# Two-layer transformer trunk with attention, grouped mixture of experts, and gated projections

A Trainium2 kernel in Tile, and a series of changes to it. Each change is traced through the code, then its result is given.

The kernel runs two layers; each computes two attention branches, merges them, projects the result, routes tokens to 32 experts in pairs and adds a gated projection. Most weights arrive through `Stream` objects, which as a rule load a chunk into a fixed arena slot, copy a hi part into one of two `his` slots on ScalarE and write the remainder over the raw bytes. `mm3` then issues three matmuls per product: hi by hi, hi by lo and lo by hi. Arena slots are reused by placing new tensors at the same offset, so the code order of reads and overwrites decides what a slot holds. Tile supplies the semaphores and the slots of tagged tiles, while `issue_after` and `declare_no_dep` add or remove single ordering edges.

## The inputs

The reference program's inputs, by name, type and shape:

~~~text
x: float32 [1, 512, 1024]
p: float32 [2, 1, 512, 256]
positions: int32 [1, 512]
g_mix: float32 [2, 1024]
w_in: float32 [2, 1024, 5120]
lam_q1: float32 [2, 64]
lam_k1: float32 [2, 64]
lam_q2: float32 [2, 64]
lam_k2: float32 [2, 64]
g_subln: float32 [2, 128]
w_br_a: float32 [2, 512, 1024]
w_br_b: float32 [2, 512, 1024]
w_o: float32 [2, 1024, 1024]
g_ffn: float32 [2, 1024]
w_router_group: float32 [2, 1024, 4]
b_router_group: float32 [2, 4]
w_router_expert: float32 [2, 1024, 32]
b_router_expert: float32 [2, 32]
w_exp_gate: float32 [2, 32, 1024, 256]
w_exp_up: float32 [2, 32, 1024, 256]
w_exp_down: float32 [2, 32, 256, 1024]
g_ple: float32 [2, 1024]
w_ple: float32 [2, 256, 1024]
w_ple_gate: float32 [2, 1024, 1024]
g_final: float32 [1024]
~~~

## The kernel

This version passes the check below. Parts that the changes do not touch are left out, as marked.

~~~python
import math
from contextlib import ExitStack
import numpy as np
import concourse.bass as bass
import concourse.tile as tile
from concourse import mybir
from concourse.bass import ds
from concourse._compat import with_exitstack
F32 = mybir.dt.float32
F32R = mybir.dt.float32r
BF = mybir.dt.bfloat16
I32 = mybir.dt.int32
AF = mybir.ActivationFunctionType
OP = mybir.AluOpType
AX = mybir.AxisListType
PSUM = bass.MemoryType.PSUM
DRAM = bass.MemoryType.DRAM
L = 2
S = 512
D = 1024
NT = S // 128
KT = D // 128
EPS = 1e-6
NG = 4
EG = 8
NE = NG * EG
HID = 256
CAP = 112
NP = NE // 2
BIG = 1024.0
NEG = -1e30
INV_FREQ = [1.0, 0.1939227432012558, 0.03760603070259094, 0.007292664609849453,
            0.0014142135623842478, 0.00027424818836152554, 5.3182957344688475e-05,
            1.0313385246263351e-05]
PAIRED = [(0, 0), (0, 1), (1, 0), (1, 1), (0, 2), (1, 2), (0, 3), (1, 3)]
PARTS = [(0, 2), (2, 1), (3, 1)]
EXPERT_SLOTS = [0, 1, 2, 3, 11, 12, 15, 16, 10, 6, 5, 4, 17, 20, 18, 9]
EXTRA = (16,)
def parted(i):
    return i % 2 == 1 and i != 3 or i in EXTRA
def expert_slots():
    q, r = list(EXPERT_SLOTS), []
    for k in range(3 * NE):
        s = next(s for s in q if s != 20 or k % 3 == 1 and k >= 13 and not parted((k - 4) // 3))
        q.remove(s)
        q.append(s)
        r.append(s)
    return r
class Pair:
    def __init__(self, hi, lo):
        self.hi, self.lo = hi, lo
    def __getitem__(self, key):
        return Pair(self.hi[key], self.lo[key])
@with_exitstack
def trunk(ctx: ExitStack, tc: tile.TileContext, a, out):
    nc = tc.nc
    const = ctx.enter_context(tc.tile_pool(name="const", bufs=1))
    base = -(-nc.sbuf_base // 64) * 64
    nc.alloc_sbuf_tensor("arena", [128, 19 * 2048], F32, align_bytes=64)
    taken = [0]
    ps = ctx.enter_context(tc.tile_pool(name="ps", bufs=1, space=PSUM))
    dram = ctx.enter_context(tc.tile_pool(name="dram", bufs=1, space=DRAM))
    td = dram.tile([S, D], F32, name="td")
    xd = dram.tile([S, D], F32, name="xd")
    ybuf = dram.tile([NP * CAP, D], F32, name="ybuf")
    odd = [False]
    places = [None]
    def at(i, shape, dt, name):
        taken[0] += 1
        return nc.alloc_sbuf_tensor_at(f"{name}{taken[0]}", shape, dt, offset=base + int(i * 8192)).ap()
    def place(i):
        if odd[0] and i < 4:
            return i + 15
        return i - 15 if odd[0] and 14 < i < 19 else i
    def slot(i, shape, dt, name):
        if i == 20:
            return places[0].tile(shape, dt, name=name, tag="s20", bufs=1)
        return at(place(i), shape, dt, name)
    def p_proj():
        return ps.tile([128, 512], F32, name="proj", tag="proj", bufs=2)
    def p_z():
        return ps.tile([128, 512], F32, name="z", tag="z", bufs=4)
    def p_av():
        return ps.tile([128, 512], F32, name="av", tag="av", bufs=2)
    def mm3(o, lhs, rhs, start, stop, **kw):
        nc.tensor.matmul(o, lhs.hi, rhs.hi, start=start, stop=False, **kw)
        nc.tensor.matmul(o, lhs.hi, rhs.lo, start=False, stop=False, **kw)
        return nc.tensor.matmul(o, lhs.lo, rhs.hi, start=False, stop=stop, **kw)
    def mm(o, lhs, rhs, n):
        for k in range(n):
            mm3(o, lhs(k), rhs(k), k == 0, k == n - 1)
    def warm(n):
        p = p_z()
        for i in range(n):
            last = nc.tensor.matmul(p, onesb, onesb[:, None, :].to_broadcast([128, 4, 128]), start=True, stop=True)
        return last
    def f(ap):
        return ap.bitcast(F32)
    split_lo = [None]
    def split(src, dst, scale=None, eng=nc.vector):
        if scale is None:
            r = nc.scalar.activation(dst.hi, src, AF.Copy)
            split_lo[0] = eng.tensor_tensor(dst.lo, src, f(dst.hi), op=OP.subtract)
        else:
            r = nc.scalar.activation(dst.hi, src, AF.Copy, scale=scale)
            nc.vector.scalar_tensor_tensor(dst.lo, src, scale, f(dst.hi), op0=OP.mult, op1=OP.subtract)
        return r
    def sigmoid(dst, src):
        nc.scalar.activation(dst, src, AF.Abs)
        nc.scalar.activation(dst, dst, AF.Exp, scale=-1.0)
        nc.scalar.activation(dst, dst, AF.Ln, bias=1.0)
        nc.vector.scalar_tensor_tensor(dst, src, 0.0, dst, op0=OP.min, op1=OP.subtract)
        return nc.scalar.activation(dst, dst, AF.Exp)
    nc.scalar.preload_act_table_set("natural_log_exp_and_others")
    tmpc = ExitStack()
    temp = tmpc.enter_context(tc.tile_pool(name="temp", bufs=1, side="right"))
    ident = const.tile([128, 128], F32, name="ident")
# ... lines 118 to 120 left out
    identb = const.tile([128, 128], BF, name="identb")
    nc.vector.tensor_copy(identb, ident)
    scr = temp.tile([128, 128], F32, name="scr")
    nc.vector.memset(scr, -1.0)
    negones = const.tile([128, 128], F32R, name="negones")
    nc.vector.tensor_copy(negones, scr)
    scr2 = temp.tile([128, 128], F32, name="scr2")
    nc.gpsimd.affine_select(scr2, scr, pattern=[[-1, 128]], compare_op=OP.is_ge, fill=0.0,
                            base=0, channel_multiplier=1)
    negtri = const.tile([128, 128], F32R, name="negtri")
    nc.vector.tensor_copy(negtri, scr2)
    ones = temp.tile([128, 128], F32, name="ones")
    nc.vector.memset(ones, 1.0)
    onesb = const.tile([128, 128], BF, name="onesb")
    nc.vector.memset(onesb, 1.0)
    later = temp.tile([128, 128], F32, name="later")
    nc.gpsimd.affine_select(later, ones, pattern=[[1, 128]], compare_op=OP.is_gt, fill=0.0,
                            base=0, channel_multiplier=-1)
    laterb = const.tile([128, 128], BF, name="laterb")
    nc.vector.tensor_copy(laterb, later)
    nonesb = const.tile([128, 128], BF, name="nonesb")
    nc.vector.memset(nonesb, -1.0)
    nlaterb = const.tile([128, 128], BF, name="nlaterb")
    nc.vector.tensor_scalar(nlaterb, later, -1.0, None, op0=OP.mult)
    lastrow = const.tile([1, NE], BF, name="lastrow")
    nc.vector.memset(lastrow, 0.0)
    nc.vector.memset(lastrow[:, NP:], float(CAP - 1))
    maskb = const.tile([128, 128], BF, name="maskb")
    nc.vector.tensor_scalar(maskb, later, -1.0, -NEG, op0=OP.add, op1=OP.mult)
    qrow = const.tile([1, 128], BF, name="qrow")
    nc.vector.memset(qrow, 0.0)
    nc.vector.memset(qrow[:, :64], 1.0)
    krow = const.tile([1, 128], BF, name="krow")
    nc.vector.memset(krow, 0.0)
    nc.vector.memset(krow[:, 64:], NEG)
    zrow = const.tile([1, NT * (NG + NE)], BF, name="zrow")
    nc.vector.memset(zrow, 0.0)
    mhalf = const.tile([128, 1], F32, name="mhalf")
    nc.vector.memset(mhalf, -0.5)
    epsc = const.tile([128, 1], F32, name="epsc")
    nc.vector.memset(epsc, EPS)
    iota32 = const.tile([128, NE], F32, name="iota32")
    nc.gpsimd.iota(iota32, pattern=[[1, NE]], base=0, channel_multiplier=0,
                   allow_small_or_imprecise_dtypes=True)
    iotac = const.tile([128, NP], F32, name="iotac")
    nc.vector.tensor_scalar(iotac, iota32[:, :NP], float(CAP), None, op0=OP.mult)
    rown = const.tile([128, 1], F32, name="rown")
    nc.gpsimd.iota(rown, pattern=[[1, 1]], base=0, channel_multiplier=1, allow_small_or_imprecise_dtypes=True)
    iotarow = const.tile([128, CAP], F32, name="iotarow")
    nc.gpsimd.iota(iotarow, pattern=[[1, CAP]], base=0, channel_multiplier=0,
                   allow_small_or_imprecise_dtypes=True)
    tokm = const.tile([128, NT], F32, name="tokm")
    nc.gpsimd.iota(tokm, pattern=[[128, NT]], base=-int(BIG), channel_multiplier=1,
                   allow_small_or_imprecise_dtypes=True)
    sub = const.tile([128, L], F32, name="sub")
    rw = const.tile([128, KT, NG + NE], F32, name="rw")
    rb = const.tile([128, L, NG + NE], F32, name="rb")
    gb = const.tile([128, D], F32, name="gb")
    gcol = const.tile([128, 2, KT], F32, name="gcol")
    rs = const.tile([128, NT], F32, name="rs")
    cos = const.tile([128, NT, 8], F32, name="cos")
    sin = const.tile([128, NT, 8], F32, name="sin")
    def rotary(temp, after):
        posi = temp.tile([128, NT], I32, name="posi")
        nc.sync.dma_start(posi, a["pos"])
        with tc.issue_after(after.ins):
            angles(temp, posi)
    def angles(temp, posi):
        pos = temp.tile([128, NT], F32, name="pos")
        nc.vector.tensor_copy(pos, posi)
        ang = temp.tile([128, NT, 8], F32, name="ang")
        kk = temp.tile([128, NT, 8], F32, name="kk")
# ... lines 193 to 211 left out
    neglam = const.tile([128, L], F32, name="neglam")
    def lambdas():
        nc.sync.dma_start(rb, a["rb"])
        nc.sync.dma_start(sub, a["subln"])
        wide = npool.tile([128, D], F32, name="wide", tag="xs", bufs=2)
# ... lines 217 to 222 left out
        lsum = npool.tile([128, L, 2], F32, name="lsum")
# ... lines 224 to 231 left out
    npool = ctx.enter_context(tc.tile_pool(name="norm", bufs=1))
    normed = [None]
    def norm(src, gain):
        pool = npool
        ss = pool.tile([128, 1], F32, name="ss", tag="ss", bufs=4)
        xs = pool.tile([128, D], F32, name="xs", tag="xs", bufs=2)
        nc.scalar.activation(xs, src, AF.Square, accum_out=ss)
        r = pool.tile([128, 1], F32, name="r", tag="r", bufs=4)
        nc.scalar.activation(r, ss, AF.Ln, scale=1.0 / D, bias=epsc[:, 0:1])
        nc.scalar.activation(r, r, AF.Exp, scale=-0.5)
        normed[0] = nc.vector.scalar_tensor_tensor(xs, src, r, gain, op0=OP.mult, op1=OP.mult)
        return xs
    def transposed(xs):
        for h in range(2):
            p = p_z()
            for k in range(4):
                nc.tensor.transpose(p[:, k * 128:(k + 1) * 128], xs[:, (4 * h + k) * 128:(4 * h + k + 1) * 128],
                                    ident)
            yield h, p.rearrange("p (k n) -> p k n", k=4)
    class Halves:
        def __init__(self, s, name):
            self.t = [Pair(slot(s[h], [128, 4, 512], F32R, f"{name}h{h}"),
                           slot(s[2 + h], [128, 4, 512], F32R, f"{name}l{h}")) for h in range(2)]
        def __call__(self, k, n0=0, n1=512):
            return self.t[k // 4][:, k % 4, n0:n1]
    def turn_in(xs, hT, t):
        for h, p in transposed(xs):
            split(p, hT.t[h][:, :, t * 128:(t + 1) * 128])
    class Stream:
        def __init__(self, srcs, raws, his=(7, 8), pieces=1, first=(), eng=nc.vector, pool=(), depth=None):
            self.pool, self.pooled = pool, None
            self.eng = eng
            self.first = first
            self.srcs, self.raw, self.low, self.done, self.i = srcs, {}, {}, {}, 0
            self.raws, self.his, self.pieces = raws, his, pieces
            self.depth = depth or len(raws)
            self.nsplit = 0
        def load(self, i, eng=nc.sync):
            if i < len(self.srcs) and i not in self.raw:
                src, shape = self.srcs[i][:2]
                s = self.raws[i % len(self.raws)]
                self.raw[i] = slot(s, list(shape), F32, "raw")
                self.low[i] = None if s == 20 else slot(s, list(shape), F32R, "wlo")
                self.loaded = eng.dma_start(self.raw[i], src)
                if len(self.srcs[i]) > 2 and self.srcs[i][2] is not None:
                    gain = self.srcs[i][2][:, :, None].to_broadcast(list(shape))
                    nc.gpsimd.tensor_tensor(self.raw[i], self.raw[i], gain, op=OP.mult)
        def apart(self, r, lows, low):
            for o in lows:
                tc.declare_no_dep(r.ins, o.ins, reason="other bytes of the chunk")
                tc.declare_no_dep(low.ins, o.ins, reason="other bytes of the chunk")
            lows.append(low)
        def split(self, i, part=None, one=None):
            if part == "lo":
                w, raw = self.done[i], self.raw[i]
                n = raw.shape[1] // self.pieces
                lows = []
                for c in range(self.pieces):
                    c = slice(c * n, (c + 1) * n)
                    if one is None:
                        r = nc.gpsimd.tensor_tensor(w.lo[:, c], raw[:, c], f(w.hi[:, c]), op=OP.subtract)
                    else:
                        r = nc.vector.scalar_tensor_tensor(w.lo[:, c], raw[:, c], one, f(w.hi[:, c]),
                                                           op0=OP.mult, op1=OP.subtract)
                    self.apart(r, lows, r)
            elif i < len(self.srcs) and i not in self.done:
                self.load(i)
                shape = list(self.srcs[i][1])
                if len(self.srcs[i]) > 2 and self.srcs[i][2] is None:
                    self.done[i] = raw = self.raw[i]
                    if len(self.srcs[i]) > 3:
                        hi, lo = self.srcs[i][3](), self.low[i]
                        with tc.issue_after(self.hi.ins), tc.issue_after(self.lo.ins):
                            lows = []
                            for c in range(2):
                                h = nc.scalar.activation(hi[:, c], raw[:, c], AF.Copy)
                                eng = nc.gpsimd if (9, c) in self.pool else nc.vector
                                r = eng.tensor_tensor(lo[:, c], raw[:, c], f(hi[:, c]), op=OP.subtract)
                                self.apart(h, lows, r)
                                if eng is nc.gpsimd:
                                    self.pooled = r
                        self.done[i] = Pair(hi, lo)
                    return
                j = self.nsplit % len(self.his)
                self.nsplit += 1
                hi = self.first[i] if i < len(self.first) else self.his[j]
                w = Pair(slot(hi, shape, F32R, "whi"), self.low[i])
                n = max(1, shape[1] // (4 if i < len(self.first) else self.pieces))
                lows = []
                for c in range(shape[1] // n):
                    eng = nc.gpsimd if (i % 3, c) in self.pool else self.eng
                    c = slice(c * n, (c + 1) * n)
                    if part == "hi":
                        nc.scalar.activation(w.hi[:, c], self.raw[i][:, c], AF.Copy)
                    else:
                        self.hi = split(self.raw[i][:, c], w[:, c], eng=nc.vector if i < len(self.first) else eng)
                        self.lo = split_lo[0]
                        self.apart(self.hi, lows, self.lo)
                self.done[i] = w
        def get(self, ahead=1):
            self.i += 1
            for j in range(ahead + 1):
                self.split(self.i - 1 + j)
            return self.done[self.i - 1]
        def ahead(self, less=0, split=False):
            if split:
                for j in range(len(self.his) - less):
                    self.split(self.i + j)
            for i in range(self.i, min(self.i + self.depth, len(self.srcs))):
                s = [self.raws[j % len(self.raws)] for j in range(i + 1)]
                if s[-1] in s[self.i - less:-1]:
                    break
                self.load(i)
    streams = [Stream([(a["win"][l, c], (128, KT, 256)) for c in range(20)]
                      + [(a["wo"][l, c], (128, KT, 256)) for c in range(4)], (5, 4, 9), pieces=2, first=(17, 15), eng=nc.gpsimd)
               for l in range(L)]
    for l in range(L):
        std = (128, KT, 256)
        odd[0] = l % 2 == 1
        ws1 = streams[l]
        ws2 = Stream([(a["wple"][l], (128, 2, D))] + [(a["wpg"][l, c], std, gcol[:, 1]) for c in range(4)], (10, 6, 4, 9), pieces=4, first=(5,))
        if l == 0:
            hT = Halves([0, 1, 2, 3], "hT")
            first = ExitStack()
            wk = first.enter_context(tc.tile_pool(name="first", bufs=1))
            xt = [wk.tile([128, D], F32, name=f"xt{t}") for t in range(NT)]
# ... lines 358 to 365 left out
            first.close()
        work = ctx.enter_context(ExitStack())
        wk = work.enter_context(tc.tile_pool(name=f"att{l}", bufs=1))
        split_at = [None]
        ws_n = [0]
        def next_ws(dt=F32R):
            ws_n[0] += 1
            return at(10 + ws_n[0] % 2 / 2, [128, 2, 512], dt, "ws")
        def values(s, stacked=False):
            if stacked:
                v = [slot(s + i, [128, 2, 8, 128], F32R, "v") for i in range(2)]
            else:
                v = Pair(slot(s, [128, NT, 512], F32R, "vhi"), slot(s + 1, [128, NT, 512], F32R, "vlo"))
            ws = [ws1.get(), ws1.get(0)]
            for c, t in PAIRED:
                w = ws[c]
                p = (p_proj if c else p_av)()[:, :256]
                mm(p, lambda k: hT(k, t * 128, (t + 1) * 128), lambda k: w[:, k], KT)
                if stacked:
                    o = v[t // 2][:, t % 2, 4 * c:4 * c + 4]
                    split_at[0] = split(p.rearrange("p (h d) -> p h d", h=4), Pair(o[:, :, :64], o[:, :, 64:]))
                else:
                    split_at[0] = split(p, v[:, t, c * 256:(c + 1) * 256])
                if t == NT - 1:
                    ws1.ahead(1 - c, c == 0)
            return v
        class Stack:
            def __init__(self, i, kl):
                u = slot(17 + i % 2, [128, 4, 512], F32R, "qk")
                self.q, self.k, self.kl = (u[:, 0], u[:, 1]), (u[:, 2], u[:, 3]), kl
            def set_q(self, p):
                for b in range(2):
                    r, o = slice(64 * b, 64 * b + 64), slice(64 - 64 * b, 128 - 64 * b)
                    nc.scalar.activation(self.q[b][r], p[r], AF.Copy, scale=0.125)
                    nc.vector.scalar_tensor_tensor(self.q[b][o], p[r], 0.125, f(self.q[b][r]),
                                                   op0=OP.mult, op1=OP.subtract)
            def set_k(self, p):
                for b in range(2):
                    r, o = slice(64 * b, 64 * b + 64), slice(64 - 64 * b, 128 - 64 * b)
                    nc.scalar.activation(self.k[b][r], p[r], AF.Copy)
                    nc.vector.tensor_copy(self.k[b][o], self.k[b][r])
                    nc.vector.tensor_tensor(self.kl[r], p[r], f(self.k[b][r]), op=OP.subtract)
            def scores(self, o, b, left, right, keys_left):
                r = slice(64 * b, 64 * b + 64)
                for last in range(2):
                    kk, qq = (self.kl[r], self.q[b][r]) if last else (self.k[b], self.q[b])
                    x, y = (kk, qq) if keys_left else (qq, kk)
                    nc.tensor.matmul(o, x[:, left], y[:, right], start=not last, stop=False, skip_group_check=True)
        def sb_qk(i):
            u = Stack(i, kls[i % 2][:, i // 2])
            w = ws1.get()
            for j in range(2):
                p = p_proj()
                mm(p, lambda k: w[:, k, j * 128:(j + 1) * 128], lambda k: hT(k), KT)
                (u.set_k if j else u.set_q)(p)
            ws1.ahead()
            return u
        def sb_head(qk, v, yT, pair, b):
            r, o64 = slice(64 * b, 64 * b + 64), slice(64 - 64 * b, 128 - 64 * b)
            off = {3: 0, 2: 256, 1: 512, 0: 896}
            spb = wk.tile([128, 2, 1408], F32R, name="spb", tag="seq", bufs=2)
            nc.gpsimd.memset(f(spb[:, :, 0:128]), 0.0)
            av = p_av()
            for kb in range(NT - 1, -1, -1):
# ... lines 430 to 436 left out
                lt = wk.tile([128, 512], F32, name="lt", tag="lt", bufs=2)[:, :n - pad]
# ... lines 438 to 452 left out
                w = wk.tile([128, 512], F32, name="w", tag="w", bufs=2)[:, :n - pad]
# ... lines 454 to 463 left out
            ty = npool.tile([128, 2, 512], F32, name="ty", tag="xs", bufs=2)
# ... lines 465 to 472 left out
        kls = [slot(13, [128, 2, 512], F32R, "kl"), wk.tile([128, 2, 512], F32R, name="kl", tag="tm", bufs=1)]
# ... lines 474 to 479 left out
        def da_tokens(tm, w, ts):
            for t in ts:
                p = p_proj()[:, :256]
                mm(p, lambda k: hT(k, t * 128, (t + 1) * 128), lambda k: w[:, k], KT)
                nc.scalar.activation(tm[:, t], p.rearrange("p (g d) -> p g d", g=4), AF.Copy)
        def da_rope(tm, t0, t1):
            n = t1 - t0
            r1, r2 = tm[:, t0:t1, :, 0:8], tm[:, t0:t1, :, 8:16]
            cb = cos[:, t0:t1, None, :].to_broadcast([128, n, 4, 8])
            sb = sin[:, t0:t1, None, :].to_broadcast([128, n, 4, 8])
            ro = wk.tile([128, 4, 2, 4, 8], F32, name="ro", tag="ro", bufs=1)[:, :, :n]
            nc.vector.tensor_tensor(ro[:, 0], r1, cb, op=OP.mult)
            nc.vector.tensor_tensor(ro[:, 1], r2, sb, op=OP.mult)
            nc.vector.tensor_tensor(ro[:, 2], r2, cb, op=OP.mult)
            nc.vector.tensor_tensor(ro[:, 3], r1, sb, op=OP.mult)
            nc.vector.tensor_tensor(r1, ro[:, 0], ro[:, 1], op=OP.subtract)
            nc.vector.tensor_tensor(r2, ro[:, 2], ro[:, 3], op=OP.add)
        def da_turned(tm, h):
            u = Stack(h, wk.tile([128, 512], F32R, name="kl", tag="lt", bufs=2))
            for j in range(2):
                p = p_proj()
                for t in range(NT):
                    nc.tensor.transpose(p[:, t * 128:(t + 1) * 128], tm[:, t, 2 * j:2 * j + 2, :], ident)
                (u.set_k if j else u.set_q)(p)
            return u
        def da_new():
            return wk.tile([128, NT, 4, 64], F32, name="tm", tag="tm", bufs=1)
        def da_scores(qk, j):
            n = 128 * (j + 1)
            zs = []
            mx = wk.tile([128, 2], F32, name="mx", tag="mx", bufs=4)
            sm = wk.tile([128, 2], F32, name="sm", tag="sm", bufs=4)
# ... lines 512 to 521 left out
            rc = wk.tile([128, 2], F32, name="rc", tag="rc", bufs=4)
# ... lines 523 to 528 left out
        def da_turn(e, j, ap):
            if j % 2 == 0:
                nc.gpsimd.memset(f(ap[:, :, j + 1, 0:128]), 0.0)
            p = p_z()
            for kb in range(j + 1):
                nc.tensor.transpose(p[:, kb * 128:(kb + 1) * 128], e[:, 0, kb * 128:(kb + 1) * 128], ident)
            c = 128 * (j % 2)
            split(p[:, :128 * (j + 1)].rearrange("p (k n) -> p k n", n=128),
                  Pair(ap[:, 0, :j + 1, c:c + 128], ap[:, 1, :j + 1, c:c + 128]))
        def da_av(av, v, ap, h, j):
            for kb in range(j + 1):
                mm3(av[:, (j - 1) * 128:(j + 1) * 128], v[:, kb, h * 128:(h + 1) * 128],
                    Pair(ap[:, 0, kb], ap[:, 1, kb]), kb == 0 and j == 1, kb == j, skip_group_check=True)
        def da_out(av, yT, h):
            sq = wk.tile([128, 512], F32, name="sq", tag="w", bufs=2)
            nc.scalar.activation(sq, av, AF.Square)
            sqs = wk.tile([128, 2, 512], F32R, name="sqs", tag="seq", bufs=2)
            split(sq, Pair(sqs[:, 0], sqs[:, 1]))
            m = p_av()
            nc.tensor.matmul(m, negones, sqs[:, 0], start=True, stop=False)
            nc.tensor.matmul(m, negones, sqs[:, 1], start=False, stop=True)
            nc.scalar.activation(sq, m, AF.Ln, scale=-1.0 / 128, bias=epsc[:, 0:1])
            nc.scalar.activation(sq, sq, AF.Exp, scale=-0.5)
            nc.vector.scalar_tensor_tensor(sq, av, sub[:, l:l + 1], sq, op0=OP.mult, op1=OP.mult)
            split(sq, yT[:, h, :])
# ... lines 554 to 561 left out
        for h in range(4):
# ... lines 563 to 567 left out
            aps = [wk.tile([128, 2, 4, 256], F32R, name="ap", tag="seq", bufs=2) for i in range(2)]
# ... lines 569 to 588 left out
        wl = low.enter_context(tc.tile_pool(name=f"low{l}", bufs=1, side="right"))
        work = ctx.enter_context(ExitStack())
        wk = work.enter_context(tc.tile_pool(name=f"mrg{l}", bufs=1))
        mT = [Pair(slot(17 + h, [128, 4, 512], F32R, f"mh{h}"),
                   wl.tile([128, 4, 512], F32R, name=f"ml{h}")) for h in range(2)]
        x = None
        for dt in range(KT):
            w = ws1.get()
            sg = npool.tile([128, 2, 512], F32, name="sg", tag="xs", bufs=2)
# ... lines 598 to 603 left out
            for j, (yT, nm) in enumerate(((yaT, "bra"), (ybT, "brb"))):
                raw = wk.tile([128, 4, 128], F32, name="brw", tag="brw", bufs=3)
                nc.sync.dma_start(raw, a[nm][l, dt])
                br = Pair(wk.tile([128, 4, 128], F32R, name="brh", tag="brh", bufs=2),
                          wk.tile([128, 4, 128], F32R, name="brl", tag="brl", bufs=2))
# ... lines 609 to 624 left out
        keep = work.enter_context(tc.tile_pool(name=f"moe{l}", bufs=1))
        routing = ctx.enter_context(ExitStack())
        wk = routing.enter_context(tc.tile_pool(name=f"route{l}", bufs=1))
        def wt(name, shape, dt=F32):
            return (keep if name in ("idx", "slots", "gm2", "cint", "fo", "rt", "gate", "cnts", "own", "fop") else wk).tile(shape, dt, name=name)
# ... lines 630 to 639 left out
        pr = ps.tile([128, 512], F32, name="rank", tag="av", bufs=2)
        rk = pr[:, :(NT + 1) * NE].rearrange("p (t e) -> p t e", e=NE)
        pi = ps.tile([128, 512], F32, name="places", tag="av", bufs=2)[:CAP, :NP]
        def first_max(src, m, oh, t0, t1, groups, n, nm):
            shape = [128, t1 - t0, groups, n]
            nc.vector.tensor_reduce(m, src, axis=AX.X, op=OP.max)
            eq = wk.tile(shape, F32, name=f"{nm}{t0}")
            nc.vector.tensor_tensor(eq, src, m[:, :, :, None].to_broadcast(shape), op=OP.is_equal)
            eqf = eq.rearrange("p t g e -> p (t g) e")
            io = iota32[:, None, :n].to_broadcast([128, shape[1] * groups, n])
            nc.vector.scalar_tensor_tensor(eqf, eqf, -99.0, io, op0=OP.mult, op1=OP.add)
            mi = wk.tile(shape[:3], F32, name=f"{nm}i{t0}")
            nc.vector.tensor_reduce(mi, eq, axis=AX.X, op=OP.min)
            nc.vector.tensor_tensor(oh, eq, mi[:, :, :, None].to_broadcast(shape), op=OP.is_equal)
        last_place = [None]
        def route(t0, t1):
# ... lines 656 to 659 left out
            oh = [wk.tile(wide, F32, name=f"oh{i}{t0}") for i in range(2)]
            first_max(el, top[:, 0, ts], oh[0], t0, t1, NG, EG, "ra")
            first_max(lg[:, ts, None, :NG], gmx[:, ts, None], goh[:, ts, None], t0, t1, 1, NG, "rg")
            e2 = wk.tile(wide, F32, name=f"rest{t0}")
# ... lines 664 to 691 left out
        ssq = wk.tile([128, NT, 3], F32, name="ssq")
        xs, spare = {}, None
        def part(t, i, cols=None):
            c0, n = cols or PARTS[i]
            xc = x[:, t][:, c0 * 256:(c0 + n) * 256]
            junk = wk.tile([128, 512], F32, name="junk", tag="junk", bufs=1)[:, :n * 256]
            nc.scalar.activation(junk, xc, AF.Square, accum_out=ssq[:, t, i:i + 1])
            first = 0 if spare else 1
            if i == first:
                xs[t] = (spare or npool).tile([128, D], F32, name="xs", tag="xs", bufs=4 if spare else 2)
            if i >= first:
                cs = slice(0 if i == first else c0 * 256, (c0 + n) * 256)
                nc.gpsimd.tensor_tensor(xs[t][:, cs], x[:, t][:, cs], gb[:, cs], op=OP.mult)
        def rstd(t):
            ss = wk.tile([128, 1], F32, name="ss", tag="ss", bufs=2)
            nc.vector.tensor_reduce(ss, ssq[:, t], axis=AX.X, op=OP.add)
            r = wk.tile([128, 1], F32, name="r", tag="r", bufs=2)
            nc.scalar.activation(r, ss, AF.Ln, scale=1.0 / D, bias=epsc[:, 0:1])
            nc.scalar.activation(r, r, AF.Exp, scale=-0.5)
            return r
        def logits(t, i):
            c0, n = PARTS[i]
            pt = p_z()[:, :n * 256]
            for k in range(2 * n):
                nc.tensor.transpose(pt[:, k * 128:(k + 1) * 128], x[:, t][:, (2 * c0 + k) * 128:(2 * c0 + k + 1) * 128],
                                    ident)
            tT = wk.tile([128, 512], F32, name="tT", tag="tT", bufs=3)[:, :n * 256]
            nc.vector.tensor_copy(tT, pt)
            for k in range(2 * n):
                r = nc.tensor.matmul(plog[:, t], tT[:, k * 128:(k + 1) * 128], rw[:, 2 * c0 + k],
                                     start=False, stop=i == 2 and k == 1, skip_group_check=True)
            return r
        for half in range(2):
            ws = [ws1.get(), ws1.get(0)]
            for cc, t in PAIRED if half else [(c, t) for c in range(2) for t in range(NT)]:
                w, c = ws[cc], 2 * half + cc
                p = p_proj()[:, :256]
                mm(p, lambda k: mT[k // 4][:, k % 4, t * 128:(t + 1) * 128], lambda k: w[:, k], KT)
                if t == NT - 1 and not half:
                    ws1.ahead(1 - cc, cc == 0)
                xc = x[:, t][:, c * 256:(c + 1) * 256]
                nc.vector.tensor_tensor(xc, xc, p, op=OP.add)
                if c:
# ... lines 735 to 738 left out
                r = rstd(t)
                last_act = nc.scalar.activation(xs[t], xs[t], AF.Copy, scale=r)
                nc.vector.scalar_tensor_tensor(lg[:, t], plog[:, t], r, rb[:, l], op0=OP.mult, op1=OP.add)
                last_td = nc.sync.dma_start(td[t * 128:(t + 1) * 128, :], xs[t])
                if t == NT - 1:
                    with tc.issue_after(last_logits.ins):
                        warm(12)
                if t:
                    route(0 if t == 1 else t, t + 1)
        low.close()
        xgs = work.enter_context(tc.tile_pool(name=f"rows{l}", bufs=1, side="right"))
        places[0] = xgs
        ring = [gb] + [npool.tile([128, D], F32, name="ring", tag="xs", bufs=2) for i in range(2)]
        turns = [0]
        def row_place():
            turns[0] += 1
            return ring[(turns[0] - 1) % 4]
# ... lines 756 to 771 left out
        def fetch(e):
            g = row_place()
            gi = nc.gpsimd.indirect_dma_start(
                out=g[:CAP], out_offset=None, in_=td,
                in_offset=bass.IndirectOffsetOnAxis(ap=idx[:, e:e + 1], axis=0), bounds_check=S - 1, oob_is_err=False)
            return g, gi
# ... lines 778 to 783 left out
        dm = wt("dm", [128, NT, NG])
        nc.vector.tensor_tensor(dm, top[:, 1], top[:, 0], op=OP.subtract)
        nc.vector.tensor_tensor(dm, dm, goh, op=OP.mult)
        m2 = wt("m2", [128, NT])
# ... lines 788 to 794 left out
        nc.vector.tensor_tensor(gate[:, 1], gate[:, 0], m2, op=OP.mult)
        def down_hi():
            return xgs.tile([128, 2, D], F32R, name="dhi", tag="dhi", bufs=1)
        order = []
        experts = [j + b * NP for j in range(NP) for b in range(2)]
        for i in range(NE + 1):
            if i < NE:
                order += [(a["wgu"][l, experts[i], h], (128, 4, 512)) for h in range(2)]
            if i:
                order.append((a["wdn"][l, experts[i - 1]], (128, 2, D), None) + ((down_hi,) if parted(i - 1) else ()))
        we = Stream(order, expert_slots(), pieces=2, depth=len(EXPERT_SLOTS))
        for i in range(13):
            we.load(i)
        with tc.issue_after(last_td.ins):
            we.load(14)
        with tc.issue_after(gs[0][1].ins):
            we.load(15, nc.gpsimd)
        one = keep.tile([128, 1], F32, name="one")
        nc.vector.memset(one, 1.0)
        with tc.issue_after(last_act.ins):
            for i in range(2):
                we.split(i, "hi")
        def unfit(pool, dst):
            bound = pool.tile([128, 2, NP], F32, name="bound")
            nc.vector.tensor_scalar(bound[:, 0], cnts[:, 1], -1.0, float(CAP), op0=OP.mult, op1=OP.add)
            nc.vector.tensor_copy(bound[:, 1], cnts[:, 0])
            lim = pool.tile([128, 2, 2, NT], F32, name="lim")
            for k in range(2):
                pl = pool.tile([128, 2 * NT, NP], F32, name="pl")
# ... lines 824 to 829 left out
        def after():
            fits = keep.tile([128, 2, NT], F32, name="fits")
# ... lines 832 to 834 left out
            ex = keep.tile([128, 2, NT], F32, name="ex")
            pl = keep.tile([128, 2 * NT, NP], F32, name="pl")
# ... lines 837 to 847 left out
        def act(wk, p, n, mine=1.0, bufs=2):
            sg = wk.tile([128, HID], F32, name="sgm", tag="sgm", bufs=bufs)[:n]
            last_exp = sigmoid(sg, p[:, :HID])
            nc.vector.tensor_tensor(sg, sg, p[:, :HID], op=OP.mult)
            return sg, (last_exp, nc.vector.scalar_tensor_tensor(sg, sg, mine, p[:, HID:], op0=OP.mult, op1=OP.mult))
        rv = nc.values_load(cint[0:1, 0:1], min_val=0, max_val=S)
        with tc.If(rv > CAP), tc.tile_pool(name=f"over{l}", bufs=1) as wk:
            govr = wk.tile([128, 2, NT], F32, name="govr")
            unfit(wk, govr)
            nc.vector.tensor_tensor(govr, govr, gate, op=OP.mult)
            ovg = wk.tile([128, NT, NE], F32, name="ovg")
            ov2 = wk.tile([128, NT, NE], F32, name="ov2")
# ... lines 860 to 863 left out
            cnt = wk.tile([128, 1], F32, name="cnt")
            nc.vector.memset(cnt, 0.0)
            with tc.For_i(0, NE, 1) as ev:
                wa = wk.tile([128, 4, 512], F32, name="fwa")
# ... lines 868 to 872 left out
                oh = wk.tile([128, NE], F32, name="foh")
                nc.vector.tensor_scalar(oh, iota32, cnt, None, op0=OP.is_equal)
                nc.vector.tensor_scalar(cnt, cnt, 1.0, None, op0=OP.add)
                for t in range(NT):
# ... lines 877 to 881 left out
                    col = wk.tile([128, NE], F32, name="col")
                    nc.vector.tensor_tensor(col, ovg[:, t], oh, op=OP.mult)
                    cs = wk.tile([128, 1], F32, name="cs")
# ... lines 885 to 890 left out
                    hid = wk.tile([128, 2, 128], F32, name="fhid")
# ... lines 892 to 901 left out
        wk = work2.enter_context(tc.tile_pool(name=f"exp{l}", bufs=1))
        ring.append(wk.tile([128, D], F32, name="ring"))
        def turn(g):
            gT = []
            for h in range(2):
                gT.append(wk.tile([128, 2, 4, CAP], F32R, name="gT", tag="gT", bufs=3))
                gT[h] = Pair(gT[h][:, 0], gT[h][:, 1])
                p = p_z()
                for k in range(4):
                    nc.tensor.transpose(p[:, k * CAP:(k + 1) * CAP], g[:CAP, (4 * h + k) * 128:(4 * h + k + 1) * 128],
                                        ident[:CAP, :CAP])
                split(p[:, :4 * CAP].rearrange("p (k n) -> p k n", k=4), gT[h])
            return gT
        last_up = [None]
        def up(gT, mine):
            p = p_proj()[:CAP, :]
            for h in range(2):
                w = we.get()
                for k in range(4):
                    last_up[0] = mm3(p, gT[h][:, k], w[:, k], h + k == 0, h + k == 4)
                we.ahead()
            with tc.high_priority():
                return act(wk, p, CAP, mine)
        def finish(j, b, sg, py):
            w = we.get()
            pt = p_z()
            for c in range(2):
                nc.tensor.transpose(pt[:, c * CAP:(c + 1) * CAP], sg[:, c * 128:(c + 1) * 128], ident[:CAP, :CAP])
            pt = pt[:, :2 * CAP].rearrange("p (c n) -> p c n", c=2)
            hid = wk.tile([128, 2, 2, CAP], F32R, name="hid", tag="hid", bufs=1)
# ... lines 932 to 939 left out
            for h in range(2):
                for c in range(2):
                    part = nc.tensor.matmul if not isinstance(w, Pair) else mm3
                    part(py[h], hid[:, c], w[:, c, h * 512:(h + 1) * 512], start=b + c == 0, stop=b + c == 2,
                         skip_group_check=True)
                if b and h:
                    done.append(nc.vector.tensor_copy(y[:, 512:], py[h]))
                elif b:
                    done.append(nc.scalar.activation(y[:, :512], py[h], AF.Copy))
            we.ahead()
            if b:
                nc.scalar.dma_start(ybuf[j * CAP:(j + 1) * CAP, :], y)
            return done
        we.split(0, "lo", one)
        gs.append(fetch(1))
        with tc.issue_after(gs[1][1].ins):
            we.split(1, "lo")
        we.load(13)
        curT, last = turn(gs[0][0]), None
        for i in range(NE):
            j, b = divmod(i, 2)
            if i == 1:
                after()
            if b == 0 and j + 2 < NP:
                gs.append(fetch(j + 2))
            if b and j + 1 < NP:
                with tc.issue_after(last_up[0].ins) if i == 1 else ExitStack():
                    nxtT = turn(gs[j + 1][0])
            if i == NE - 2:
                praw = row_place().rearrange("p (t n) -> p t n", t=NT)
                with tc.issue_after(we.loaded.ins):
                    nc.sync.dma_start(praw, a["p"][l])
            before = i and acted
            sg, acted = up(curT, own[:CAP, b, j:j + 1])
            if last:
# ... lines 975 to 977 left out
            if b:
                curT = nxtT
        done = finish(*last)
        with tc.issue_after(we.loaded.ins), tc.issue_after((we.pooled or gs[-1][1]).ins):
            for i in range(4):
                ws2.load(i)
        work2.close()
        pT = xgs.tile([128, 2, 2, 512], F32R, name="pT", tag="dhi", bufs=1)
        pT = Pair(pT[:, 0], pT[:, 1])
        for t in range(NT):
# ... lines 988 to 990 left out
            ts = slice(t * 128, (t + 1) * 128)
            split(p[:, :256].rearrange("p (k n) -> p k n", k=2), pT[:, :, ts])
        with tc.issue_after(before[0].ins), tc.issue_after(before[1].ins):
            wp = ws2.get(0)
        with tc.issue_after(done[0].ins), tc.issue_after(done[1].ins):
            ws2.split(1)
        pp = [slot(11 + h, [128, 2, D], F32, f"pp{h}") for h in range(2)]
        for t in range(NT):
            for h in range(2):
                p = p_proj()
                mm(p, lambda k: pT[:, k, t * 128:(t + 1) * 128], lambda k: wp[:, k, h * 512:(h + 1) * 512], 2)
                nc.scalar.activation(pp[t // 2][:, t % 2, h * 512:(h + 1) * 512], p, AF.Copy)
        with tc.issue_after(done[0].ins), tc.issue_after(done[1].ins):
            ws2.ahead(0, True)
        nc.sync.dma_start(gb, a["gains"][3 * l + 3])
        gT = Halves([15, 16, 17, 18], "gT")
        for t in range(NT):
            ygs = slot(t, [128, 2, D], F32, "yg")
            for i in range(2):
                yg = ygs[:, i]
                got = nc.gpsimd.indirect_dma_start(
                    out=yg, out_offset=None, in_=ybuf,
                    in_offset=bass.IndirectOffsetOnAxis(ap=slots[:, i, t:t + 1], axis=0),
                    bounds_check=NP * CAP - 1, oob_is_err=False)
                nc.vector.scalar_tensor_tensor(x[:, t], yg, gm2[:, i, t:t + 1], x[:, t], op0=OP.mult, op1=OP.add)
            xs = npool.tile([128, D], F32, name="xs", tag="xs", bufs=2)
            ss = npool.tile([128, 1], F32, name="ss", tag="ss", bufs=4)
# ... lines 1018 to 1022 left out
        if l + 1 < L:
            odd[0] = not odd[0]
            with tc.issue_after(got.ins):
                streams[l + 1].load(0, nc.gpsimd)
            odd[0] = not odd[0]
        work2.close()
        work.close()
        work = ctx.enter_context(ExitStack())
        wk = work.enter_context(tc.tile_pool(name=f"ple{l}", bufs=1))
        ssq = wk.tile([128, NT, 3], F32, name="ssq2")
        nc.vector.memset(ssq, 0.0)
        xs, spare = {}, wk
        for half in range(2):
            ws = [ws2.get(), ws2.get(0)]
            if half:
                if l + 1 < L:
                    odd[0] = not odd[0]
                    for i in range(2):
                        streams[l + 1].split(i)
                    odd[0] = not odd[0]
            banks = {}
            for cc, t in PAIRED:
                w, c = ws[cc], 2 * half + cc
                if cc == 0:
                    banks[t] = (p_av if t % 2 else p_proj)()
                mm(banks[t][:, cc * 256:(cc + 1) * 256], lambda k: gT(k, t * 128, (t + 1) * 128), lambda k: w[:, k], KT)
                if t == NT - 1 and not half:
                    ws2.ahead(1 - cc, cc == 0)
                    if cc and l + 1 < L:
                        odd[0] = not odd[0]
                        streams[l + 1].load(1, nc.gpsimd)
                        odd[0] = not odd[0]
                wide = not half or t < NT - 1
                if wide and cc == 0:
                    continue
                c0, n = (2 * half, 512) if wide else (c, 256)
                p = banks[t] if wide else banks[t][:, cc * 256:(cc + 1) * 256]
                r = rs[:, t:t + 1]
                s = wk.tile([128, 512], F32, name="ps", tag="ps", bufs=3)[:, :n]
# ... lines 1062 to 1064 left out
                z = wk.tile([128, 512], F32, name="pz", tag="pz", bufs=3)[:, :n]
# ... lines 1066 to 1090 left out
    def __init__(self, halves):
        self.h = halves
    def __getitem__(self, key):
        t = key[1]
        return self.h[t // 2][:, t % 2]
def _layout(i):
    c = np.ascontiguousarray
    def cols(w, n):
        l, k, m = w.shape
        return w.reshape(l, k // 128, 128, m // n, n).transpose(0, 3, 2, 1, 4)
# ... lines 1101 to 1103 left out
    def inter(p, q, n):
        l, k, m = p.shape
        return np.stack([p.reshape(l, k, m // n, n), q.reshape(l, k, m // n, n)], 3).reshape(l, k, 2 * m)
# ... lines 1107 to 1135 left out
def kernel(**inputs):
# ... lines 1137 to 1141 left out
    for name, v in arrays.items():
        feed[f"in_{name}_dram"] = v
        aps[name] = nc.dram_tensor(f"in_{name}_dram", v.shape, mybir.dt.from_np(v.dtype), kind="ExternalInput").ap()
    out = nc.dram_tensor("out_0_dram", (S, D), F32, kind="ExternalOutput").ap()
# ... lines 1146 to 1150 left out
~~~

## The check

Each version is built for the chip and then run in the instruction-level simulator with its race detector on. The run must end, and the outputs must be finite and agree with the reference within bounds. A version can fail by a data race (a PSUM bank conflict among them), a semaphore race, a deadlock, NaN or inf, wrong values, a read of memory that it has not written, or a refusal by the build. The simulator fills memory that was never written with NaN and refuses most reads of bytes that still belong to an earlier tile. Tile gives a tile its slot at its first write; tiles of one tag take their slots in the order in which the code first writes them, while other ready work may be reordered; a deadlock over slots is found when the kernel is built.

## Change 1, to the kernel above

~~~diff
--- before.py
+++ after.py
@@ -285,15 +285,13 @@
             if part == "lo":
                 w, raw = self.done[i], self.raw[i]
                 n = raw.shape[1] // self.pieces
-                lows = []
                 for c in range(self.pieces):
                     c = slice(c * n, (c + 1) * n)
                     if one is None:
-                        r = nc.gpsimd.tensor_tensor(w.lo[:, c], raw[:, c], f(w.hi[:, c]), op=OP.subtract)
+                        nc.gpsimd.tensor_tensor(w.lo[:, c], raw[:, c], f(w.hi[:, c]), op=OP.subtract)
                     else:
-                        r = nc.vector.scalar_tensor_tensor(w.lo[:, c], raw[:, c], one, f(w.hi[:, c]),
-                                                           op0=OP.mult, op1=OP.subtract)
-                    self.apart(r, lows, r)
+                        nc.vector.scalar_tensor_tensor(w.lo[:, c], raw[:, c], one, f(w.hi[:, c]),
+                                                       op0=OP.mult, op1=OP.subtract)
             elif i < len(self.srcs) and i not in self.done:
                 self.load(i)
                 shape = list(self.srcs[i][1])
~~~

The change drops the `lows` list and the `self.apart` call from the "lo" branch of `Stream.split`, so its pieces carry no `declare_no_dep`. Two things are to be checked: whether every dependency Tile may now draw between pieces can be met in the order the code issues them, and whether each piece of `w.lo` overwrites only `raw` bytes that its own subtraction has read.

Only `we.split(0, "lo", one)` and `we.split(1, "lo")` enter this branch. `we` is built with `pieces=2`, so each call issues two subtractions over a (128, 4, 512) chunk. Chunk 0's pair runs on VectorE through `scalar_tensor_tensor`, chunk 1's on GPSIMD through `tensor_tensor`. If Tile links the two pieces of a chunk, the edge starts at piece 0 and ends at piece 1, in the order of the `for c` loop and on one engine. Piece 0 needs the load and the hi part, which `we.load(i)` and `we.split(i, "hi")` issued earlier; chunk 0's also needs the memset of `one`, and chunk 1's the `fetch(1)` that `issue_after` names. All of these are issued earlier, so no edge leads back to it.

`raw[i]` and `low[i]` come from `slot` with the same slot number and shape, 8192 bytes per partition. Piece 0 reads and writes rows 0:2, bytes 0 to 4095; piece 1 takes rows 2:4, bytes 4096 to 8191. Each written element replaces the raw element it was computed from, and `w.hi` lies apart in slot 7 or 8. The values stay the same.

Verdict: it passes the check.

Result: the version passed the check.

## Change 2, to the kernel above

~~~diff
--- before.py
+++ after.py
@@ -1001,7 +1001,7 @@
                 mm(p, lambda k: pT[:, k, t * 128:(t + 1) * 128], lambda k: wp[:, k, h * 512:(h + 1) * 512], 2)
                 nc.scalar.activation(pp[t // 2][:, t % 2, h * 512:(h + 1) * 512], p, AF.Copy)
         with tc.issue_after(done[0].ins), tc.issue_after(done[1].ins):
-            ws2.ahead(0, True)
+            ws2.ahead()
         nc.sync.dma_start(gb, a["gains"][3 * l + 3])
         gT = Halves([15, 16, 17, 18], "gT")
         for t in range(NT):
@@ -1033,7 +1033,7 @@
         nc.vector.memset(ssq, 0.0)
         xs, spare = {}, wk
         for half in range(2):
-            ws = [ws2.get(), ws2.get(0)]
+            ws = [ws2.get(), ws2.get()]
             if half:
                 if l + 1 < L:
                     odd[0] = not odd[0]
@@ -1047,7 +1047,7 @@
                     banks[t] = (p_av if t % 2 else p_proj)()
                 mm(banks[t][:, cc * 256:(cc + 1) * 256], lambda k: gT(k, t * 128, (t + 1) * 128), lambda k: w[:, k], KT)
                 if t == NT - 1 and not half:
-                    ws2.ahead(1 - cc, cc == 0)
+                    ws2.ahead(1 - cc)
                     if cc and l + 1 < L:
                         odd[0] = not odd[0]
                         streams[l + 1].load(1, nc.gpsimd)
~~~

The change makes `ws2.ahead` load without splitting at two calls, and lets the second `ws2.get` of each half split one chunk beyond the one it returns. Two things are to be checked: whether the `his` slot that receives that further chunk's hi part holds nothing the matmuls on `ws[0]` still read, and whether each `ws2` chunk is loaded and split before its first matmul.

`ws2` has five chunks and the default `his=(7, 8)`. Chunk 0 goes to `first=(5,)` but still raises `nsplit` to 1, so `ws2.split(1)` puts chunk 1's hi part in `self.his[1]`, slot 8. In half 0 the first `ws2.get()` sets `self.i` to 2 and splits chunk 2 into slot 7, which makes `nsplit` 3. The second sets `self.i` to 3, finds chunk 2 done and splits chunk 3: 3 % 2 is 1, so slot 8 again.

Both calls run while the list `ws` is built, before the `PAIRED` loop issues a matmul. Every `mm3` with `w = ws[0]` then reads chunk 1's hi tensor in slot 8, whose bytes now belong to chunk 3's.

Loading and splitting are in order: `ws2.load(i)` brings chunks 0 to 3, `ws2.ahead()` brings chunk 4, and `get` splits what it returns. The reuse of slot 8 is what breaks, and on a chip these matmuls would also multiply by the wrong weights.

Verdict: it reads memory that it has not written, or goes out of bounds.

Result: the version read memory that it had not written, or went out of bounds.

~~~text
RuntimeError: Attempt to read data for sbuf tensor whi401_7684 (id: 926) accessed memory that's potentially conflicting with
  - whi417_7899 (line 70, id: 951)
~~~

## Change 3, to the kernel above

~~~diff
--- before.py
+++ after.py
@@ -387,7 +387,7 @@
                 else:
                     split_at[0] = split(p, v[:, t, c * 256:(c + 1) * 256])
                 if t == NT - 1:
-                    ws1.ahead(1 - c, c == 0)
+                    ws1.ahead(1 - c)
             return v
         class Stack:
             def __init__(self, i, kl):
@@ -722,7 +722,7 @@
                                      start=False, stop=i == 2 and k == 1, skip_group_check=True)
             return r
         for half in range(2):
-            ws = [ws1.get(), ws1.get(0)]
+            ws = [ws1.get(), ws1.get()]
             for cc, t in PAIRED if half else [(c, t) for c in range(2) for t in range(NT)]:
                 w, c = ws[cc], 2 * half + cc
                 p = p_proj()[:, :256]
~~~

The change stops `ws1.ahead` in `values` from splitting, and lets the second `ws1.get` before the output-projection matmuls split one chunk further. Two things are to be checked: whether chunks left unsplit in `values` are split by a later `get` before their matmuls, and whether the further chunk's hi part goes to a `his` slot that no pending matmul on `ws[0]` or `ws[1]` reads.

`get` calls `self.split(self.i - 1)` on its own chunk before returning it, and `split` loads a chunk that is missing. A chunk that `ws1.ahead(1 - c)` no longer splits is therefore split by the next `get`, after the `PAIRED` loop has issued every matmul on the two chunks before it. `nsplit` rises by one per chunk, so past the two `first` chunks, chunk n takes slot 7 when n is even and 8 when odd. The first place holds.

The stream ends with the four `wo` chunks, 20 to 23, and half 0 takes 20 and 21. Chunk 20's hi part lies in slot 7, chunk 21's in slot 8. The second `ws1.get()` sets `self.i` to 22 and, with `ahead=1`, also calls `split(22)`, whose hi part goes to slot 7. No matmul of the half has been issued yet. The matmuls on `ws[0]` then read chunk 20's hi tensor from bytes that chunk 22's now owns. A chip would use the wrong weights too.

Verdict: it reads memory that it has not written, or goes out of bounds.

Result: the version read memory that it had not written, or went out of bounds.

~~~text
RuntimeError: Attempt to read data for sbuf tensor whi136_3836 (id: 409) accessed memory that's potentially conflicting with
  - whi142_3985 (line 70, id: 433)
~~~

## Change 4, on top of change 1

~~~diff
--- before.py
+++ after.py
@@ -41,7 +41,7 @@
 def expert_slots():
     q, r = list(EXPERT_SLOTS), []
     for k in range(3 * NE):
-        s = next(s for s in q if s != 20 or k % 3 == 1 and k >= 13 and not parted((k - 4) // 3))
+        s = next(s for s in q if s != 20 or (k >= 4 and k % 6 == 4))
         q.remove(s)
         q.append(s)
         r.append(s)
@@ -85,7 +85,7 @@
     def mm3(o, lhs, rhs, start, stop, **kw):
         nc.tensor.matmul(o, lhs.hi, rhs.hi, start=start, stop=False, **kw)
         nc.tensor.matmul(o, lhs.hi, rhs.lo, start=False, stop=False, **kw)
-        return nc.tensor.matmul(o, lhs.lo, rhs.hi, start=False, stop=stop, **kw)
+        nc.tensor.matmul(o, lhs.lo, rhs.hi, start=False, stop=stop, **kw)
     def mm(o, lhs, rhs, n):
         for k in range(n):
             mm3(o, lhs(k), rhs(k), k == 0, k == n - 1)
@@ -279,7 +279,6 @@
         def apart(self, r, lows, low):
             for o in lows:
                 tc.declare_no_dep(r.ins, o.ins, reason="other bytes of the chunk")
-                tc.declare_no_dep(low.ins, o.ins, reason="other bytes of the chunk")
             lows.append(low)
         def split(self, i, part=None, one=None):
             if part == "lo":
@@ -793,6 +792,8 @@
         nc.vector.tensor_tensor(gate[:, 1], gate[:, 0], m2, op=OP.mult)
         def down_hi():
             return xgs.tile([128, 2, D], F32R, name="dhi", tag="dhi", bufs=1)
+        def parted(i):
+            return i % 2 == 1
         order = []
         experts = [j + b * NP for j in range(NP) for b in range(2)]
         for i in range(NE + 1):
@@ -804,9 +805,9 @@
         for i in range(13):
             we.load(i)
         with tc.issue_after(last_td.ins):
-            we.load(14)
+            we.load(13)
         with tc.issue_after(gs[0][1].ins):
-            we.load(15, nc.gpsimd)
+            we.load(14, nc.gpsimd)
         one = keep.tile([128, 1], F32, name="one")
         nc.vector.memset(one, 1.0)
         with tc.issue_after(last_act.ins):
@@ -910,13 +911,12 @@
                                         ident[:CAP, :CAP])
                 split(p[:, :4 * CAP].rearrange("p (k n) -> p k n", k=4), gT[h])
             return gT
-        last_up = [None]
         def up(gT, mine):
             p = p_proj()[:CAP, :]
             for h in range(2):
                 w = we.get()
                 for k in range(4):
-                    last_up[0] = mm3(p, gT[h][:, k], w[:, k], h + k == 0, h + k == 4)
+                    mm3(p, gT[h][:, k], w[:, k], h + k == 0, h + k == 4)
                 we.ahead()
             with tc.high_priority():
                 return act(wk, p, CAP, mine)
@@ -952,7 +952,6 @@
         gs.append(fetch(1))
         with tc.issue_after(gs[1][1].ins):
             we.split(1, "lo")
-        we.load(13)
         curT, last = turn(gs[0][0]), None
         for i in range(NE):
             j, b = divmod(i, 2)
@@ -961,8 +960,7 @@
             if b == 0 and j + 2 < NP:
                 gs.append(fetch(j + 2))
             if b and j + 1 < NP:
-                with tc.issue_after(last_up[0].ins) if i == 1 else ExitStack():
-                    nxtT = turn(gs[j + 1][0])
+                nxtT = turn(gs[j + 1][0])
             if i == NE - 2:
                 praw = row_place().rearrange("p (t n) -> p t n", t=NT)
                 with tc.issue_after(we.loaded.ins):
~~~

The change alters which expert chunks may take slot 20 and which are `parted`, renumbers the preloads, and drops `last_up`, its `issue_after` and one `declare_no_dep`. Two things are to be checked: whether slot 20, whose `low` is None, goes only to down-projection chunks that are not `parted`, and whether preloads 13 and 14 and the unordered `turn` leave every slot and `gT` wait satisfiable.

`order` puts expert e's down chunk at k = 3e + 4 for e up to 30, and expert 31's at 95. The new test admits slot 20 only where k % 6 == 4, which is 3e + 4 with e even. The local `parted`, defined before `order` is built, is true for odd experts only. Such a chunk has three fields, `split` keeps it as raw, and its `low` of None is never indexed.

Positions 13 and 14 pass over 20 and take 18 and 9, 15 takes 0, and 16 takes 20. The version it starts from also loaded slots 18 and 9 at these two lines. Chunks 15 and 16 are loaded by the first `we.ahead()` in `up`, after the `tc.If` block and after the matmuls on chunk 0, which held slot 0; chunk 34, next in slot 20, enters the window of 16 at `self.i` 19.

`gT` has `bufs=3`. The second `nxtT` tile waits for `curT[0]`, freed by the h = 0 matmuls of the following `up`, which need nothing from `nxtT`. The lost `declare_no_dep` adds only earlier-to-later edges.

Verdict: it passes the check.

Result: the version passed the check.

## Change 5, on top of change 4

~~~diff
--- before.py
+++ after.py
@@ -34,10 +34,7 @@
             1.0313385246263351e-05]
 PAIRED = [(0, 0), (0, 1), (1, 0), (1, 1), (0, 2), (1, 2), (0, 3), (1, 3)]
 PARTS = [(0, 2), (2, 1), (3, 1)]
-EXPERT_SLOTS = [0, 1, 2, 3, 11, 12, 15, 16, 10, 6, 5, 4, 17, 20, 18, 9]
-EXTRA = (16,)
-def parted(i):
-    return i % 2 == 1 and i != 3 or i in EXTRA
+EXPERT_SLOTS = [0, 1, 2, 3, 11, 12, 15, 16, 10, 6, 5, 4, 17, 18, 9, 20]
 def expert_slots():
     q, r = list(EXPERT_SLOTS), []
     for k in range(3 * NE):
@@ -276,10 +273,6 @@
                 if len(self.srcs[i]) > 2 and self.srcs[i][2] is not None:
                     gain = self.srcs[i][2][:, :, None].to_broadcast(list(shape))
                     nc.gpsimd.tensor_tensor(self.raw[i], self.raw[i], gain, op=OP.mult)
-        def apart(self, r, lows, low):
-            for o in lows:
-                tc.declare_no_dep(r.ins, o.ins, reason="other bytes of the chunk")
-            lows.append(low)
         def split(self, i, part=None, one=None):
             if part == "lo":
                 w, raw = self.done[i], self.raw[i]
@@ -299,12 +292,10 @@
                     if len(self.srcs[i]) > 3:
                         hi, lo = self.srcs[i][3](), self.low[i]
                         with tc.issue_after(self.hi.ins), tc.issue_after(self.lo.ins):
-                            lows = []
                             for c in range(2):
-                                h = nc.scalar.activation(hi[:, c], raw[:, c], AF.Copy)
+                                nc.scalar.activation(hi[:, c], raw[:, c], AF.Copy)
                                 eng = nc.gpsimd if (9, c) in self.pool else nc.vector
                                 r = eng.tensor_tensor(lo[:, c], raw[:, c], f(hi[:, c]), op=OP.subtract)
-                                self.apart(h, lows, r)
                                 if eng is nc.gpsimd:
                                     self.pooled = r
                         self.done[i] = Pair(hi, lo)
@@ -314,7 +305,6 @@
                 hi = self.first[i] if i < len(self.first) else self.his[j]
                 w = Pair(slot(hi, shape, F32R, "whi"), self.low[i])
                 n = max(1, shape[1] // (4 if i < len(self.first) else self.pieces))
-                lows = []
                 for c in range(shape[1] // n):
                     eng = nc.gpsimd if (i % 3, c) in self.pool else self.eng
                     c = slice(c * n, (c + 1) * n)
@@ -323,17 +313,14 @@
                     else:
                         self.hi = split(self.raw[i][:, c], w[:, c], eng=nc.vector if i < len(self.first) else eng)
                         self.lo = split_lo[0]
-                        self.apart(self.hi, lows, self.lo)
                 self.done[i] = w
-        def get(self, ahead=1):
+        def get(self):
             self.i += 1
-            for j in range(ahead + 1):
-                self.split(self.i - 1 + j)
+            self.split(self.i - 1)
             return self.done[self.i - 1]
-        def ahead(self, less=0, split=False):
-            if split:
-                for j in range(len(self.his) - less):
-                    self.split(self.i + j)
+        def ahead(self, less=0):
+            for j in range(len(self.his) - less):
+                self.split(self.i + j)
             for i in range(self.i, min(self.i + self.depth, len(self.srcs))):
                 s = [self.raws[j % len(self.raws)] for j in range(i + 1)]
                 if s[-1] in s[self.i - less:-1]:
@@ -373,7 +360,7 @@
                 v = [slot(s + i, [128, 2, 8, 128], F32R, "v") for i in range(2)]
             else:
                 v = Pair(slot(s, [128, NT, 512], F32R, "vhi"), slot(s + 1, [128, NT, 512], F32R, "vlo"))
-            ws = [ws1.get(), ws1.get(0)]
+            ws = [ws1.get(), ws1.get()]
             for c, t in PAIRED:
                 w = ws[c]
                 p = (p_proj if c else p_av)()[:, :256]
@@ -384,7 +371,7 @@
                 else:
                     split_at[0] = split(p, v[:, t, c * 256:(c + 1) * 256])
                 if t == NT - 1:
-                    ws1.ahead(1 - c, c == 0)
+                    ws1.ahead(1 - c)
             return v
         class Stack:
             def __init__(self, i, kl):
@@ -719,13 +706,13 @@
                                      start=False, stop=i == 2 and k == 1, skip_group_check=True)
             return r
         for half in range(2):
-            ws = [ws1.get(), ws1.get(0)]
+            ws = [ws1.get(), ws1.get()]
             for cc, t in PAIRED if half else [(c, t) for c in range(2) for t in range(NT)]:
                 w, c = ws[cc], 2 * half + cc
                 p = p_proj()[:, :256]
                 mm(p, lambda k: mT[k // 4][:, k % 4, t * 128:(t + 1) * 128], lambda k: w[:, k], KT)
                 if t == NT - 1 and not half:
-                    ws1.ahead(1 - cc, cc == 0)
+                    ws1.ahead(1 - cc)
                 xc = x[:, t][:, c * 256:(c + 1) * 256]
                 nc.vector.tensor_tensor(xc, xc, p, op=OP.add)
                 if c:
@@ -987,7 +974,7 @@
             ts = slice(t * 128, (t + 1) * 128)
             split(p[:, :256].rearrange("p (k n) -> p k n", k=2), pT[:, :, ts])
         with tc.issue_after(before[0].ins), tc.issue_after(before[1].ins):
-            wp = ws2.get(0)
+            wp = ws2.get()
         with tc.issue_after(done[0].ins), tc.issue_after(done[1].ins):
             ws2.split(1)
         pp = [slot(11 + h, [128, 2, D], F32, f"pp{h}") for h in range(2)]
@@ -997,7 +984,7 @@
                 mm(p, lambda k: pT[:, k, t * 128:(t + 1) * 128], lambda k: wp[:, k, h * 512:(h + 1) * 512], 2)
                 nc.scalar.activation(pp[t // 2][:, t % 2, h * 512:(h + 1) * 512], p, AF.Copy)
         with tc.issue_after(done[0].ins), tc.issue_after(done[1].ins):
-            ws2.ahead(0, True)
+            ws2.ahead()
         nc.sync.dma_start(gb, a["gains"][3 * l + 3])
         gT = Halves([15, 16, 17, 18], "gT")
         for t in range(NT):
@@ -1029,7 +1016,7 @@
         nc.vector.memset(ssq, 0.0)
         xs, spare = {}, wk
         for half in range(2):
-            ws = [ws2.get(), ws2.get(0)]
+            ws = [ws2.get(), ws2.get()]
             if half:
                 if l + 1 < L:
                     odd[0] = not odd[0]
@@ -1043,7 +1030,7 @@
                     banks[t] = (p_av if t % 2 else p_proj)()
                 mm(banks[t][:, cc * 256:(cc + 1) * 256], lambda k: gT(k, t * 128, (t + 1) * 128), lambda k: w[:, k], KT)
                 if t == NT - 1 and not half:
-                    ws2.ahead(1 - cc, cc == 0)
+                    ws2.ahead(1 - cc)
                     if cc and l + 1 < L:
                         odd[0] = not odd[0]
                         streams[l + 1].load(1, nc.gpsimd)
~~~

The change puts slot 20 last in `EXPERT_SLOTS`, removes `apart`, and makes `get` split only its own chunk while `ahead` always splits up to `len(self.his) - less` chunks. Two things are to be checked: whether every hi part split in `ahead` lands in a `his` slot or `dhi` tile whose readers are already issued, and whether the dependencies kept without `apart` form no cycle with `issue_after`.

`his` has two slots, so a split into them replaces the hi part put there two splits back. `up` calls `we.ahead()` after each half's matmuls. For expert 0 the two calls reach chunks 2 and 3, which take the slots of chunks 0 and 1, just read. For experts 1 to 30 the call after h = 1 reaches the next expert's first chunk, whose slot 7 the h = 0 matmuls have read. `finish`, which takes the down chunk lying between two experts' pairs, reaches the second chunk, whose slot 8 the h = 1 matmuls have read. In the paired loops `ahead(1)` splits one chunk after the last matmul on `ws[0]`, into that chunk's slot or, where `ws[0]` is a `first` chunk, into slot 7, and `ahead(0)` follows the last on `ws[1]`. `sb_qk` calls `ws1.ahead()` after both products on its chunk, and any `ws1.ahead()` in the lines left out already had to follow its chunk's matmuls, since it loads into that chunk's raw slot, where the lo part lies. Among the experts only the odd ones take the one `dhi` tile, and the previous odd expert's `finish` stands in an earlier iteration.

Without `apart`, Tile may order the copy or subtraction of a later piece behind an earlier piece's subtraction. Those edges run from earlier code to later. `issue_after(self.hi.ins)` and `issue_after(self.lo.ins)` name a split already issued, so their edges run the same way and no circle closes. Positions 13 to 16 still take 18, 9, 0 and 20.

Verdict: it passes the check.

Result: the version passed the check.

## Change 6, to the kernel above

~~~diff
--- before.py
+++ after.py
@@ -954,7 +954,6 @@
         gs.append(fetch(1))
         with tc.issue_after(gs[1][1].ins):
             we.split(1, "lo")
-        we.load(13)
         curT, last = turn(gs[0][0]), None
         for i in range(NE):
             j, b = divmod(i, 2)
@@ -963,8 +962,7 @@
             if b == 0 and j + 2 < NP:
                 gs.append(fetch(j + 2))
             if b and j + 1 < NP:
-                with tc.issue_after(last_up[0].ins) if i == 1 else ExitStack():
-                    nxtT = turn(gs[j + 1][0])
+                nxtT = turn(gs[j + 1][0])
             if i == NE - 2:
                 praw = row_place().rearrange("p (t n) -> p t n", t=NT)
                 with tc.issue_after(we.loaded.ins):
@@ -991,7 +989,7 @@
             ts = slice(t * 128, (t + 1) * 128)
             split(p[:, :256].rearrange("p (k n) -> p k n", k=2), pT[:, :, ts])
         with tc.issue_after(before[0].ins), tc.issue_after(before[1].ins):
-            wp = ws2.get(0)
+            wp = ws2.get()
         with tc.issue_after(done[0].ins), tc.issue_after(done[1].ins):
             ws2.split(1)
         pp = [slot(11 + h, [128, 2, D], F32, f"pp{h}") for h in range(2)]
~~~

The change removes the explicit `we.load(13)` and the `issue_after` around the first `nxtT` turn, and lets `ws2.get` for `wp` split the next chunk too. Two things are to be checked: whether chunk 13 is still loaded into slot 20 before its use without a slot deadlock, and whether chunk 1 of `ws2`, split under `before`, writes a `his` slot no expert matmul still needs.

Chunk 13 is expert 3's down chunk, and `expert_slots` gives it slot 20. The first `we.ahead()` in `up` runs with `self.i` at 1 and walks chunks 1 to 16. Slot 20 is not among those of chunks 1 to 12, so `self.load(13)` runs there, after the `tc.If` block like the removed line. Chunk 34, next in slot 20, enters the window at `self.i` 19, past chunk 13. In `gT`, `bufs=3` holds `curT` and the first `nxtT` tile. The second waits for `curT[0]`, freed by the h = 0 matmuls at i = 1, which read only `curT[0]` and chunk 2.

Chunk 0 of `ws2` raises `nsplit` to 1, so chunk 1's hi part goes to slot 8. `we` alternates 7 and 8 over gate and up chunks alone, so slot 8 last held expert 31's second chunk. Its matmuls are issued in `up`, before `finish(*last)`. `before` names instructions already issued, and `ws2.split(1)` then finds chunk 1 done and adds nothing.

Verdict: it passes the check.

Result: the version passed the check.

## Change 7, on top of change 6

~~~diff
--- before.py
+++ after.py
@@ -989,7 +989,7 @@
             ts = slice(t * 128, (t + 1) * 128)
             split(p[:, :256].rearrange("p (k n) -> p k n", k=2), pT[:, :, ts])
         with tc.issue_after(before[0].ins), tc.issue_after(before[1].ins):
-            wp = ws2.get()
+            wp = ws2.get(0)
         with tc.issue_after(done[0].ins), tc.issue_after(done[1].ins):
             ws2.split(1)
         pp = [slot(11 + h, [128, 2, D], F32, f"pp{h}") for h in range(2)]
~~~

The change makes the `ws2.get` that returns `wp` split only that chunk, leaving chunk 1 to `ws2.split(1)` under `issue_after` on `done`. Two things are to be checked: whether ordering chunk 1's split after `done[0]` and `done[1]` forms no cycle with the matmuls and loads around it, and whether chunk 1 is split once, into a free `his` slot, before `ws[0]` is read.

`finish(*last)` handles expert 31, where `b` is 1. It appends the ScalarE copy of `py[0]` as `done[0]` and the VectorE copy of `py[1]` as `done[1]`. Both are issued before `ws2.split(1)`, and both wait on expert 31's down matmuls, which read nothing of `ws2`. The new edges lead from `done[0]` to chunk 1's ScalarE copies and from `done[1]` to its VectorE subtractions. Chunk 1's load is issued earlier, in the loop over `ws2.load(i)`. The `pp` matmuls read `wp` in slots 5 and 10 and `pT`, so nothing leads back to `done`.

`ws2.get(0)` splits chunk 0 alone and leaves `nsplit` at 1. `ws2.split(1)` then takes `self.his[1]`, slot 8, whose last expert reader is the h = 1 matmul group of `up` for expert 31. Chunk 1 enters `self.done`, so `ws2.ahead(0, True)` and the later `ws2.get()` skip it, and chunk 2 goes to slot 7. The split stands ahead of the `PAIRED` loop that reads `ws[0]`.

Verdict: it passes the check.

Result: the version passed the check.
